# A change to a kernel

A Trainium2 kernel in Tile. Each change is traced through the code before it is run; then its result is given, and at the end why.

## The inputs

From the reference program:

~~~python
D_MODEL = 1024
BATCH = 1
SEQ = 2048
DEPTH = 1
CHUNK = 64
MIX_WIDTH = D_MODEL
RET_WIDTH = MIX_WIDTH // 2
RWKV_WIDTH = MIX_WIDTH - RET_WIDTH
RET_HEADS = 4
RET_HEAD_DIM = RET_WIDTH // RET_HEADS
RWKV_HEAD_DIM = 64
RWKV_HEADS = RWKV_WIDTH // RWKV_HEAD_DIM
DECAY_LORA = 64
AAA_LORA = 64
GATE_LORA = 128
RWKV_COLS = 3 * RWKV_WIDTH + DECAY_LORA + AAA_LORA + GATE_LORA
IN_COLS = 4 * RET_WIDTH + RWKV_COLS
N_GROUPS = 4
EXPERTS_PER_GROUP = 8
N_EXPERTS = N_GROUPS * EXPERTS_PER_GROUP
TOP_K = 2
D_EXPERT = 512
MOE_BLOCK = 128
ROPE_BASE = 10000.0
NORM_EPS = 1e-6
RET_GN_EPS = 1e-5
RWKV_GN_EPS = 64e-5
kernel_name = 'hymba_retnet_rwkv7_hiermoe_block'
_drawn_inputs = setup_inputs
def setup_inputs(seed: int = 0) -> dict:
    key = jax.random.key(seed)
    ks = jax.random.split(key, 24)
    L, D = DEPTH, D_MODEL
    nrm = lambda k, shape, s: jax.random.normal(k, shape, jnp.float32) * s
    return {
        'x': nrm(ks[0], (BATCH, SEQ, D), 1.0),
        'norm1_gain': 1.0 + nrm(ks[1], (L, D), 0.02),
        'w_in': nrm(ks[2], (L, D, IN_COLS), D ** -0.5),
        'ret_gn_gain': 1.0 + nrm(ks[3], (L, RET_WIDTH), 0.02),
        'rwkv_mu': jax.random.uniform(ks[4], (L, RWKV_COLS), jnp.float32),
        'rwkv_w0': nrm(ks[5], (L, RWKV_WIDTH), 0.5) + 0.5,
        'rwkv_w_up': nrm(ks[6], (L, DECAY_LORA, RWKV_WIDTH), 0.5 * DECAY_LORA ** -0.5),
        'rwkv_a0': nrm(ks[7], (L, RWKV_WIDTH), 0.5),
        'rwkv_a_up': nrm(ks[8], (L, AAA_LORA, RWKV_WIDTH), 0.5 * AAA_LORA ** -0.5),
        'rwkv_g_up': nrm(ks[9], (L, GATE_LORA, RWKV_WIDTH), GATE_LORA ** -0.5),
        'rwkv_k_k': 0.85 + nrm(ks[10], (L, RWKV_WIDTH), 0.05),
        'rwkv_k_a': 1.0 + nrm(ks[11], (L, RWKV_WIDTH), 0.05),
        'rwkv_r_k': nrm(ks[12], (L, RWKV_HEADS, RWKV_HEAD_DIM), 0.1),
        'rwkv_gn_gain': 1.0 + nrm(ks[13], (L, RWKV_WIDTH), 0.02),
        'w_out': nrm(ks[14], (L, MIX_WIDTH, D), MIX_WIDTH ** -0.5),
        'norm2_gain': 1.0 + nrm(ks[15], (L, D), 0.02),
        'w_route_group': nrm(ks[16], (L, D, N_GROUPS), D ** -0.5),
        'b_route_group': nrm(ks[17], (L, N_GROUPS), 0.01),
        'w_route_expert': nrm(ks[18], (L, D, N_EXPERTS), D ** -0.5),
        'b_route_expert': nrm(ks[19], (L, N_EXPERTS), 0.01),
        'w_gate': nrm(ks[20], (L, N_EXPERTS, D, D_EXPERT), D ** -0.5),
        'w_up': nrm(ks[21], (L, N_EXPERTS, D, D_EXPERT), D ** -0.5),
        'w_down': nrm(ks[22], (L, N_EXPERTS, D_EXPERT, D), D_EXPERT ** -0.5),
        'final_norm_gain': 1.0 + nrm(ks[23], (D,), 0.02),
    }
def setup_inputs(seed=0):
    import zlib
    import numpy as np
    out = dict(_drawn_inputs(seed))
    spreads = {}
    factors = {'ret_gn_gain': 13.111,
     'rwkv_k_k': 24.046,
     'rwkv_gn_gain': 14.589,
     'b_route_group': 24.42,
     'b_route_expert': 14.198,
     'final_norm_gain': 8.472,
     'norm2_gain': 4.261}
    for name, (base, spread) in spreads.items():
        noise = np.random.default_rng([zlib.crc32(name.encode()), seed]).standard_normal(out[name].shape)
        drawn = base * np.exp(spread * noise) if base else spread * noise
        out[name] = __import__('jax').numpy.asarray(drawn.astype(out[name].dtype))
    for name, factor in factors.items():
        out[name] = (out[name] * factor).astype(out[name].dtype)
    return out
~~~

## The kernel

This version passes the check below. Parts that the changes do not touch are left out, as marked.

~~~python
import math
from contextlib import ExitStack
import numpy as np
import concourse.bass as bass
import concourse.tile as tile
from concourse import mybir
F32 = mybir.dt.float32
F32R = mybir.dt.float32r
BF16 = mybir.dt.bfloat16
I32 = mybir.dt.int32
AF = mybir.ActivationFunctionType
ALU = mybir.AluOpType
AX = mybir.AxisListType
PSUM = bass.MemoryType.PSUM
DRAM = bass.MemoryType.DRAM
S = 2048
TS = 2176
D = 1024
G = 512
NG = S // G
SG = 256
C0 = math.exp(-0.5)
ADL, ADB, NXS = (0, 1), 0, 2
YB, TB, HB = (2, 1), 1, 13
PRI, PRW, PRF, PRC, PRO = 2000, 10000, 6000, 10000, 0
PB = (2,) * 6 + (1,) * 4
XPL = (1, 3, 5)
NAH = 0
NFS = 6
FB = (2, 2, 2, 2, 2, 2, 2, 1, 1)
NRAW, NSP = 7, ((4, 0, 0), (4, 0, 0), (4, 0, 0))
SPLITS = ("av ap av vp", "av ap av av", "av ap av vp")
PRP, PRQ, PRN, PRA, PRM, PRT = 2000, 7000, 8, 6, 0, 0
RSC = 128.0 ** -0.5
PC = {"mu": (0, 14), "w0": (14, 4), "a0": (18, 4), "k_k": (22, 4), "k_a": (26, 4), "r_k": (30, 4),
      "gn": (34, 4), "rgn": (38, 4)}
CC = {}
def _const_blob():
    p = np.arange(128)
    parts = []
    def add(name, a):
        a = np.asarray(a, np.float32).reshape(128, -1)
        off = sum(x.shape[1] for x in parts)
        CC[name] = (off, a.shape[1])
        parts.append(a)
    same = (p[:, None] // 64 == p[None, :] // 64).astype(np.float32)
    add("ident", np.eye(128))
# ... lines 48 to 58 left out
    for h in range(4):
        e = np.exp(lg[h] * np.abs(n - m))
        dm.append(np.where((m // 64) <= (n // 64), e, 0.0) * RSC)
    add("dmask", np.concatenate(dm, 1))
    add("qdec", np.stack([np.exp(lg[h] * (p + 1.0)) * RSC for h in range(4)], 1))
# ... lines 64 to 66 left out
def _xident():
    xi = np.zeros((4, 32, 8, 32), np.float32)
    for q in range(4):
        for r in range(8):
            xi[q, :, r, 4 * r + q] = 1.0
    return xi.reshape(128, 8, 32)
def _const_blob2():
    p = np.arange(128)
    off, parts = {}, []
    def add(name, a):
        a = np.asarray(a, np.float32)
        off[name] = (sum(x.shape[1] for x in parts), a.shape[1])
        parts.append(a)
    add("ident", np.eye(128))
    add("tris", (p[:, None] < p[None, :]))
# ... lines 82 to 89 left out
SPARE = np.tile((S + np.arange(TS) % 128).astype(np.float32).reshape(16, -1), (8, 1))
def _rope_tables():
    half = 64
    inv = np.float32(10000.0) ** (-(np.arange(half, dtype=np.float32)) / np.float32(half))
    inv = (10000.0 ** (-np.arange(half, dtype=np.float64) / half)).astype(np.float32)
    ang = (np.arange(S, dtype=np.float32)[None, :] * inv[:, None]).astype(np.float32)
    c, s = np.cos(ang.astype(np.float64)), np.sin(ang.astype(np.float64))
    return (np.concatenate([c, c], 0).astype(np.float32), np.concatenate([s, -s], 0).astype(np.float32))
def build(tc, A, out, dbg=None, phases=3):
    nc = tc.nc
    V, SC, GP, PE, SY = nc.vector, nc.scalar, nc.gpsimd, nc.tensor, nc.sync
    es = ExitStack()
    dram = es.enter_context(tc.tile_pool(name="dram", bufs=1, space=DRAM))
    pf_d = dram.tile([14, 128, S], F32, name="pf_d")
    mx_d = dram.tile([8, 128, S], F32, name="mx_d")
    h_d = dram.tile([S + 128, D], F32, name="h_d")
    xt_d = dram.tile([S, D], F32, name="xt_d")
    tab_d = dram.tile([32 * TS, 1], F32, name="tab_d")
    tw_d = dram.tile([32 * TS, 1], F32, name="tw_d")
    nl_d = dram.tile([16, 32, 32, 32], F32, name="nl_d")
    xl_d = dram.tile([16, 32, 32, 32], F32, name="xl_d")
    def mk(lab):
        if dbg is not None:
            dbg.setdefault("marks", []).append((lab, int(nc.get_next_instruction_name()[2:])))
    def mm(o, l, r, start=True, stop=True):
        PE.matmul(o, l, r, start=start, stop=stop)
    def rsqrt(pool, v, n, tag):
        y = pool.tile([128, n], F32, name=f"rs_y{n}", tag=f"rsy{n}")
        t = pool.tile([128, n], F32, name=f"rs_t{n}", tag=f"rst{n}")
        hx = pool.tile([128, n], F32, name=f"rs_h{n}", tag=f"rsh{n}")
        V.tensor_scalar(y.bitcast(I32), v.bitcast(I32), 1, None, op0=ALU.arith_shift_right)
        V.tensor_scalar(y.bitcast(I32), y.bitcast(I32), -1.0, float(0x5F3759DF), op0=ALU.mult, op1=ALU.add)
        V.tensor_scalar(hx, v, -0.5, None, op0=ALU.mult)
        for _ in range(3):
            V.tensor_tensor(t, y, y, op=ALU.mult)
            V.tensor_tensor(t, t, hx, op=ALU.mult)
            V.scalar_tensor_tensor(y, t, 1.5, y, op0=ALU.add, op1=ALU.mult)
        return y
    def split_w(hl, raw):
        SC.copy(hl[:, 0], raw)
        V.tensor_tensor(hl[:, 1], raw, hl[:, 0].bitcast(F32), op=ALU.subtract)
    def split_ps(ps, dst_h, dst_l):
        SC.copy(dst_h, ps)
        V.tensor_tensor(dst_l, ps, dst_h.bitcast(F32), op=ALU.subtract)
    rw, ga = ExitStack(), ExitStack()
    def opener(stack, side):
        return lambda n, b, **kw: stack.enter_context(tc.tile_pool(name=n, bufs=b, side=side, reuse_waits="tile", **kw))
    lp, gp = opener(rw, "left"), opener(ga, "right")
    tr, rp, sm, cp = lp("tr", 8), lp("rp", 1), lp("sm", 2), lp("cp", 1)
    pb, pr, py, pz = lp("pb", 2, space=PSUM), lp("pr", 1, space=PSUM), lp("py", 1, space=PSUM), lp("pz", 1, space=PSUM)
# ... lines 140 to 142 left out
    if True:
        cst = cp.tile([128, CST.shape[1]], F32, name="cst")
        SY.dma_start(cst, A["cst"])
        csg = gc.tile([128, CSG.shape[1]], F32, name="csg")
        SY.dma_start(csg, A["csg"])
        def cc(n, t=cst):
            o, w = CC[n]
            return t[:, o:o + w]
        ident, blk2, sel2, maskp = cc("ident"), cc("blk2"), cc("sel2"), cc("maskp")
        scanm, dmask, qdec, kdec = cc("scanm"), cc("dmask", csg), cc("qdec", csg), cc("kdec", csg)
        pcol = cp.tile([128, 42], F32, name="pcol")
        SY.dma_start(pcol, A["pcol"])
        def pcl(n, i):
            o, _ = PC[n]
            return pcol[:, o + i:o + i + 1]
        def pcr(n):
            o, w = PC[n]
            return pcol[:, o:o + w]
        pd = cp.tile([128, 14 + 4 * 4], F32, name="pd")
# ... lines 162 to 167 left out
        hrg = cp.tile([128, 4], F32, name="hrg")
        V.tensor_scalar(hrg, pcr("rgn"), 0.5, None, op0=ALU.mult)
        hrk = cp.tile([128, 4], F32, name="hrk")
        V.tensor_scalar(hrk, pcr("r_k"), 0.5, None, op0=ALU.mult)
        lw = cp.tile([128, 2, 512], F32, name="lw")
# ... lines 173 to 175 left out
        g1c = cp.tile([128, 8], F32, name="g1c")
        SY.dma_start(g1c, A["g1c"])
        prevc = cp.tile([128, 14], F32, name="prevc")
        V.memset(prevc, 0.0)
        epsn = cp.tile([128, 1], F32, name="epsn")
        V.memset(epsn, 1e-6)
        sbd = cp.tile([128, 4, 128], F32, name="sbd")
        V.memset(sbd, 0.0)
        srt = gc.tile([128, 4, 128], F32, name="srt")
        V.memset(srt, 0.0)
        inv_ = [cp.tile([128, 4, 2, 128], F32, name=f"inv{i}") for i in range(2)]
        for b_ in inv_:
            GP.memset(b_, 0.0)
        mbd = cp.tile([128, 4, 128], F32, name="mbd")
        GP.memset(mbd, 0.0)
        wbd = cp.tile([128, 4, 128], F32, name="wbd")
        GP.memset(wbd, 0.0)
        def soon():
            return tc.high_priority(offset=PRI)
        def wchunk(src):
            raw = wr.tile([128, 512], F32, name="wraw")
            SY.dma_start(raw, src)
            hl = wh.tile([128, 2, 512], F32R, name="whl")
            with soon():
                SC.copy(hl[:, 0], raw)
                V.tensor_tensor(hl[:, 1], raw, hl[:, 0].bitcast(F32), op=ALU.subtract)
            return hl
        def gemm_fm(i, nT):
            ps = pj.tile([128, 512], F32, name="pj")
            for kh in range(2):
                hl = wchunk(A["win"][i, :, kh * 512:(kh + 1) * 512])
                for k in range(4):
                    wa, wb = (hl[:, z, k * 128:(k + 1) * 128] for z in range(2))
                    n = nT[kh * 4 + k]
                    mm(ps, wa, n[:, 0], kh + k == 0, False)
                    mm(ps, wa, n[:, 1], False, False)
                    mm(ps, wb, n[:, 0], False, kh == 1 and k == 3)
            return ps
        def gemm_v(i, nT):
            ps = [pj.tile([128, 2, 256], F32, name="pj") for _ in range(2)]
            for kh in range(4):
                hl = wchunk(A["wv"][i, kh // 2, :, (kh % 2) * 512:(kh % 2 + 1) * 512])
                for q in range(2):
                    for z in range(2):
                        sl = slice((q * 2 + z) * 128, (q * 2 + z + 1) * 128)
                        for k in range(2):
                            wa, wb = (hl[:, y, k * 256:(k + 1) * 256] for y in range(2))
                            n = nT[kh * 2 + k]
                            mm(ps[q][:, z], n[:, 0, sl], wa, z + k + kh == 0, False)
# ... lines 225 to 227 left out
        XN = {}
        def norm_a(g):
            ss = sm.tile([128, 4, 2], F32, name="ss1")
            for tt in range(4):
                r0 = g * G + tt * 128
                if g == 0:
                    xr = ntp.tile([128, 2, 512], F32, name=f"nT{tt}")
                    SY.dma_start(xr.rearrange("p z c -> p (z c)"), A["x"][r0:r0 + 128, :])
                for hf in range(2):
                    if g == 0:
                        xt = xr[:, hf]
                    else:
                        xt = ev.tile([128, 512], F32, name="ev")
# ... lines 241 to 243 left out
            for k in range(8):
                xs.append(xp.tile([128, 512], F32, name=f"x{k}"))
                SY.dma_start(xs[k], A["xt"][k * 128:(k + 1) * 128, g * G:(g + 1) * G])
            v = sm.tile([128, 4], F32, name="v1")
# ... lines 248 to 250 left out
        def norm_b(g):
            (xs, rs), nT = XN.pop(g), []
            ps = pj.tile([128, 512], F32, name="pj")
            for tt in range(4):
                mm(ps[:, tt * 128:(tt + 1) * 128], rs[:, tt:tt + 1].to_broadcast([128, 128]), ident, tt == 0, tt == 3)
            rsb = ev.tile([128, 512], F32, name="ev")
            with soon():
                SC.copy(rsb, ps)
            for k in range(8):
                n = ntp.tile([128, 2, 512], F32R, name=f"nT{k}")
                with soon():
                    (GP if k in XPL else V).tensor_tensor(xs[k], xs[k], rsb, op=ALU.mult)
                    SC.activation(n[:, 0], xs[k], AF.Copy, scale=g1c[:, k:k + 1])
                    V.scalar_tensor_tensor(n[:, 1], xs[k], g1c[:, k:k + 1], n[:, 0].bitcast(F32),
                                           op0=ALU.mult, op1=ALU.subtract)
                nT.append(n)
            return nT
        def rwkv_proj(g, nT):
            for ti in (12, 13, 4, 5, 6, 7, 0, 1, 2, 3, 8, 9, 10, 11):
                ps = gemm_fm(12 + ti, nT)
                fo = ev.tile([128, 512], F32, name="ev")
# ... lines 272 to 279 left out
                elif ti == 13:
                    SC.activation(fo, fo, AF.Tanh, scale=0.5)
                    GP.tensor_scalar(fo, fo, 0.5, 0.5, op0=ALU.mult, op1=ALU.add)
                SY.dma_start(pf_d[ti, :, g * G:(g + 1) * G], fo)
        def head_center(y, nh, hd, eps, sq):
            y3 = y.rearrange("p (h d) -> p h d", h=nh)
            s1 = sm.tile([128, nh], F32, name=f"hs{nh}", tag=f"hs{nh}")
            V.tensor_reduce(s1, y3, axis=AX.X, op=ALU.add)
            V.tensor_scalar(s1, s1, -1.0 / hd, None, op0=ALU.mult)
            GP.tensor_tensor(y3, y3, s1[:, :, None].to_broadcast([128, nh, hd]), op=ALU.add)
            SC.activation(sq, y, AF.Square)
            v1 = sm.tile([128, nh], F32, name=f"hv{nh}", tag=f"hv{nh}")
            V.tensor_reduce(v1, sq.rearrange("p (h d) -> p h d", h=nh), axis=AX.X, op=ALU.add)
            V.tensor_scalar(v1, v1, 1.0 / hd, eps, op0=ALU.mult, op1=ALU.add)
            rs = rsqrt(sm, v1, nh, "hn")
            GP.tensor_tensor(y3, y3, rs[:, :, None].to_broadcast([128, nh, hd]), op=ALU.mult)
        ST, FN = {}, {}
        def rwkv_prep(u):
            t0 = u * 128
            mk(f'prep{u}')
            ar = rp.tile([128, 4, 2, 128], F32, name="ar", bufs=2)
            pt = rp.tile([128, 4, 2, 2, 128], F32, name="pt", bufs=2)
            bkt = rp.tile([128, 2, 512], F32, name="bkt", bufs=2)
            uv = rp.tile([128, 2, 512], F32, name="uv", bufs=2)
            bon = rp.tile([128, 4, 128], F32, name="bon", bufs=3)
            wc = rp.tile([128, 4, 2], F32, name="wc", bufs=2)
            def tmp(tag="tr", **kw):
                return tr.tile([128, 512], F32, name=tag, tag=tag, **kw)
            f3 = lambda x: x.rearrange("p (f t) -> p f t", f=4)
            c8 = lambda x: x.rearrange("p (c t) -> p c t", t=64)
            lo = tr.tile([128, 128], F32, name="lo", bufs=1)
            lg = tr.tile([128, 128], F32, name="lg", bufs=3)
# ... lines 312 to 316 left out
            psw = pb.tile([128, 4, 128], F32, name="pb")
            for i in range(4):
                mm(psw[:, i], lw[0:64, 0, i * 128:(i + 1) * 128], lo[0:64], i == 0, i == 3)
            psa = pb.tile([128, 4, 128], F32, name="pb")
# ... lines 321 to 334 left out
            pss = pb.tile([128, 8], F32, name="pb")
            for i in range(4):
                mm(pss, f3(kk2)[:, i], sel2[:, i * 8:(i + 1) * 8], i == 0, i == 3)
            inv8 = sm.tile([128, 8], F32, name="inv8")
# ... lines 339 to 341 left out
            psi = pb.tile([128, 4, 128], F32, name="pb")
# ... lines 343 to 350 left out
            bk = tr.tile([128, 8, 128], F32, name="bk", bufs=1)
# ... lines 352 to 364 left out
            psb = pb.tile([128, 4, 128], F32, name="pb")
            mm(psb.rearrange("p f t -> p (f t)"), blk2, rt)
            V.tensor_tensor(bon, psb, f3(vt), op=ALU.mult)
            psv = pb.tile([128, 512], F32, name="pb")
# ... lines 369 to 377 left out
            for i in range(0, 4, 2):
                for h in range(2):
                    hs = slice(h * 64, h * 64 + 64)
                    psp = pb.tile([128, 4, 128], F32, name="pb")
# ... lines 382 to 387 left out
                pst = pb.tile([128, 2, 2, 128], F32, name="pb")
# ... lines 389 to 397 left out
            ln = rp.tile([128, 32, 32], F32, name="ln")
            xl = rp.tile([128, 8, 32], F32, name="xl")
            tm = rp.tile([128, 80], F32, name="tm")
# ... lines 401 to 412 left out
        def rwkv_inv(u):
# ... lines 414 to 417 left out
            t1s = rp.tile([128, 4, 32], F32, name="t1s")
            t2s = rp.tile([128, 4, 32], F32, name="t2s")
# ... lines 420 to 427 left out
            ps = py.tile([128, 3, 4, 32], F32, name="psi")
# ... lines 429 to 440 left out
        def rwkv_chain(u):
# ... lines 442 to 444 left out
            for c in range(2):
                psr = pr.tile([128, 8, 64], F32, name="psr")
# ... lines 447 to 450 left out
                rs_ = rp.tile([128, 4, 64], F32, name="rs_")
# ... lines 452 to 454 left out
                if c == 0:
                    yt = tr.tile([128, 512], F32, name="yt", bufs=2)
                SC.copy(yt[c * 64:c * 64 + 64], psr[64:128].rearrange("p h v -> p (h v)"))
                psu = pz.tile([128, 4, 64], F32, name="psz")
# ... lines 459 to 463 left out
                pss_ = pz.tile([128, 4, 128], F32, name="psz")
# ... lines 465 to 470 left out
                psy = [q.tile([128, 4, 64], F32, name=n)[0:64] for q, n in ((pz, "psz"), (pr, "psr"))]
# ... lines 472 to 478 left out
        def rwkv_fin(u):
# ... lines 480 to 483 left out
            head_center(yt, 8, 64, 64e-5, py.tile([128, 512], F32, name="psi"))
            psn = py.tile([128, 4, 128], F32, name="psi")
# ... lines 486 to 490 left out
            psg = py.tile([128, 4, 128], F32, name="psi")
# ... lines 492 to 495 left out
        VT = {}
        def ret_head(g, h, nT, cs_t, sn_t):
            def rope(ps, nm):
                t1 = rk.tile([128, 512], F32, name=nm)
                t_2 = ev.tile([128, 512], F32, name="ev")
                with soon():
                    V.tensor_tensor(t1, ps, cs_t, op=ALU.mult)
                    V.tensor_tensor(t_2[0:64], ps[64:128], sn_t[64:128], op=ALU.mult)
                    V.tensor_tensor(t_2[64:128], ps[0:64], sn_t[0:64], op=ALU.mult)
                GP.tensor_tensor(t1, t1, t_2, op=ALU.add)
                return t1
            kT = rope(gemm_fm(4 + h, nT), "kT")
            qT = rope(gemm_fm(h, nT), "qT")
            gs = rk.tile([128, 512], F32, name="gs")
# ... lines 510 to 513 left out
            if h % 2 == 0:
                vtm = gc.tile([128, 4, 256], F32, name="vtm")
# ... lines 516 to 524 left out
        def core(g, h, kT, qT, gs, vtm):
# ... lines 526 to 528 left out
            pst = pk.tile([128, 4, 128], F32, name=pkn)
            for b in range(4):
                PE.transpose(pst[:, b], kT[:, b * 128:(b + 1) * 128], ident)
            ktm = rc.tile([128, 4, 128], F32, name="rc")
            SC.activation(ktm, pst, AF.Copy, scale=kdec[:, h:h + 1])
            pss = pk.tile([128, 4, 128], F32, name=pkn)
# ... lines 535 to 537 left out
            sT = rc.tile([128, 4, 128], F32, name="rc")
            V.tensor_tensor(sT, pss, dmask[:, None, h * 128:(h + 1) * 128].to_broadcast([128, 4, 128]), op=ALU.mult)
            psk = pk.tile([128, 4, 128], F32, name=pkn)
            for b in range(4):
                mm(psk[:, b], ktm[:, b], vtm[:, b, vs], b == 0, b == 3)
            sb = rc.tile([128, 4, 128], F32, name="rc")
# ... lines 544 to 547 left out
            psy = pk.tile([128, 512], F32, name=pkn)
# ... lines 549 to 551 left out
            y = rc.tile([128, 512], F32, name="rc")
            SC.activation(y, psy, AF.Copy, scale=qdec[:, h:h + 1])
            psy = pk.tile([128, 512], F32, name=pkn)
# ... lines 555 to 557 left out
            head_center(y, 4, 128, 1e-5, pk.tile([128, 512], F32, name=pkn))
            psn = pk.tile([128, 512], F32, name=pkn)
            for b in range(4):
                PE.transpose(psn[:, b * 128:(b + 1) * 128], y[:, b * 128:(b + 1) * 128], ident)
            mo = rc.tile([128, 512], F32, name="rc")
# ... lines 563 to 565 left out
        for g in range(NG):
# ... lines 567 to 590 left out
            cs_t = gc.tile([128, 512], F32, name="cs_t")
            sn_t = gc.tile([128, 512], F32, name="sn_t")
# ... lines 593 to 602 left out
    rwp, tpp, accl = lp("rwp", NRAW), lp("tpp", 2, space=PSUM), lp("accl", 3, space=PSUM)
    k2, s2, accr = kp("k2", 1), kp("s2", 2), kp("accr", 3, space=PSUM)
    mrp, wop7, wop, hxp, xhp, mtp = gp("mrp", 2), gp("wop7", 1), gp("wop", 1), gp("hxp", 3), gp("xhp", 2), gp("mtp", 2)
    if True:
        ct = k2.tile([128, CST2.shape[1]], F32, name="ct")
# ... lines 608 to 611 left out
        g2b = k2.tile([128, D], F32, name="g2b")
        SY.dma_start(g2b, A["g2"].broadcast_to([128, D]))
        wrt = k2.tile([128, 8, 36], F32, name="wrt")
        SY.dma_start(wrt, A["wr"])
        brt = k2.tile([128, 36], F32, name="brt")
        SY.dma_start(brt, A["br"].broadcast_to([128, 36]))
        wgt = k2.tile([128, 16, 2], F32, name="wgt")
        base = k2.tile([128, 32], F32, name="base")
        V.tensor_copy(base, eoff)
        g2c = k2.tile([128, 8], F32, name="g2c")
        SY.dma_start(g2c, A["g2c"])
        V.tensor_tensor(wrt, wrt, g2c[:, :, None].to_broadcast([128, 8, 36]), op=ALU.mult)
        fill = hxp.tile([128, 2, TS // 16], F32, name="w4")
        GP.memset(fill[:, 1], 0.0)
        SY.dma_start(fill[:, 0], A["spare"])
        for z, d in enumerate((tab_d, tw_d)):
# ... lines 628 to 630 left out
        wo = [(wop7 if k == 7 else wop).tile([128, 2, 1024], F32R, name=f"wo{k}") for k in range(8)]
        for k in range(7, -1, -1):
            for hf in range(2):
                raw = mrp.tile([128, 512], F32, name="mraw")
# ... lines 635 to 637 left out
        def w4(t):
            return rwp.tile([128, D], F32, name="raw") if t >= PRN else hxp.tile([128, D], F32, name="w4")
        def tile2(t):
            r0 = t * 128
            mT = []
            for z in range(1, -1, -1):
                raw = mrp.tile([128, 512], F32, name="mraw").rearrange("p (k t) -> p k t", k=4)
                SY.dma_start(raw, mx_d[z * 4:z * 4 + 4, :, r0:r0 + 128].rearrange("k p t -> p k t"))
                m = mtp.tile([128, 2, 4, 128], F32R, name="mT")
# ... lines 647 to 650 left out
            ps = [accr.tile([128, 512], F32, name="acc") for _ in range(2)]
# ... lines 652 to 663 left out
        def post(tiles):
            t0, n = tiles[0][0], len(tiles)
            ss = s2.tile([128, 2, 2], F32, name="ss")[:, 0:n]
            psl = tpp.tile([128, n, 36], F32, name="tp")
            for q, (t, hx) in enumerate(tiles):
                xT = []
                for hf in range(2):
                    ps = accl.tile([128, 4, 128], F32, name="acc") if t >= PRA else tpp.tile([128, 4, 128], F32, name="tp")
                    for k in range(4):
                        PE.transpose(ps[:, k], hx[:, (hf * 4 + k) * 128:(hf * 4 + k + 1) * 128], ident)
                    xT.append(xhp.tile([128, 4, 128], F32, name="xh"))
                    SC.copy(xT[hf], ps)
                for hf in range(2):
                    sq = xhp.tile([128, 512], BF16, name="sq", bufs=1)
                    SC.activation(sq, hx[:, hf * 512:(hf + 1) * 512], AF.Square, accum_out=ss[:, q, hf:hf + 1])
                SY.dma_start(h_d[t * 128:(t + 1) * 128, :], hx)
                for k in range(8):
                    mm(psl[:, q], xT[k // 4][:, k % 4], wrt[:, k], q + k == 0, q == n - 1 and k == 7)
            def sm_(nm, *shape, dt=F32, **kw):
                return s2.tile([128, 2, *shape], dt, name=nm, **kw)[:, 0:n]
            def over(x, m):
                return x[:, :, None].to_broadcast([128, n, m])
            def row(x, m):
                return x[:, None, :].to_broadcast([128, n, m])
# ... lines 688 to 694 left out
            def first(val, m_, iot, nm):
                m = sm_(nm + "m")
                V.tensor_reduce(m, val, axis=AX.X, op=ALU.max)
                eq = sm_(nm + "e", m_)
                V.tensor_tensor(eq, val, over(m, m_), op=ALU.is_equal)
                V.scalar_tensor_tensor(eq, eq, -64.0, row(iot, m_), op0=ALU.mult, op1=ALU.add)
                i = sm_(nm + "i")
                V.tensor_reduce(i, eq, axis=AX.X, op=ALU.min)
                V.tensor_tensor(eq, eq, over(i, m_), op=ALU.is_equal)
                return m, eq
# ... lines 705 to 717 left out
            oh = s2.tile([128, 2, 2, 32], F32, name="oh", bufs=1)[:, :, 0:n]
# ... lines 719 to 723 left out
            psc = tpp.tile([128, n + 1, 32], F32, name="tp")
            for q in range(n + 1):
                for i in range(min(q + 1, n)):
                    mm(psc[:, q], tris if i == q else ones, os_[:, i], q == 0, q == n and i == n - 1)
            ps_ = sm_("ps", 32, bufs=1)
            V.tensor_tensor(ps_, psc[:, 0:n], row(base, 32), op=ALU.add)
            V.tensor_tensor(base, base, psc[:, n], op=ALU.add)
            sl = s2.tile([128, 2, 2], F32, name="sl")[:, :, 0:n]
# ... lines 732 to 734 left out
            si = s2.tile([128, 2, 2], I32, name="si")[:, :, 0:n]
            V.tensor_copy(si, sl)
            for q in range(n):
                for j in range(2):
                    GP.indirect_dma_start(out=tab_d, out_offset=bass.IndirectOffsetOnAxis(ap=si[:, j, q:q + 1], axis=0),
                                          in_=tokv[:, t0 + q:t0 + q + 1], in_offset=None)
            ge = sm_("ge", 4)
# ... lines 742 to 752 left out
            for q in range(n):
                for j in range(2):
                    GP.indirect_dma_start(out=tw_d, out_offset=bass.IndirectOffsetOnAxis(ap=si[:, j, q:q + 1], axis=0),
                                          in_=wgt[:, t0 + q, j:j + 1], in_offset=None)
            for q, (t, hx) in enumerate(tiles):
# ... lines 758 to 760 left out
        for n in PB:
            tiles = []
            for _ in range(n):
                mk(f"wout{t}")
                tiles.append((t, tile2(t)))
                t += 1
            PEND.append(tiles)
            if len(PEND) > 1:
                mk(f"post{PEND[0][0][0]}")
                with tc.high_priority(offset=PRP):
                    post(PEND.pop(0))
        ET = mybir.EngineType
        MS = {ET.PE, ET.Activation, ET.DVE, ET.Pool}
        mk("post15")
        first = ExitStack()
        first.enter_context(tc.manual_schedule(engines={ET.DVE}))
        with tc.high_priority(offset=PRP):
            post(PEND.pop(0))
        wo_.close()
        gp = opener(p2, "right")
        hlp = lp("hlp", HB)
        xbp, hdp, htp, yop, xtp, tmp = gp("xbp", 1), gp("hdp", 1), gp("htp", 2), gp("yop", 2), gp("xtp", 2), gp("tmp", TB)
        xbs = [xbp.tile([128 - 64 * i, D], F32, name=f"xb{i}") for i in range(2)]
        hd1 = xbp.tile([64, 512], F32, name="hd1")
        for t in (*xbs, hd1):
            GP.memset(t, 0.0)
        zr = xbp.tile([128, 512], BF16, name="zr")
        GP.memset(zr, 0.0)
        RAW, LD = [], []
        def raw_load(src):
            raw = rwp.tile([128, D], F32, name="raw")
            ld = SY.dma_start(raw.rearrange("p (k c) -> p k c", k=src.shape[1]) if len(src.shape) == 3 else raw, src)
            if LD:
                tc.add_manual_dep(ld.ins, LD.pop().ins.name, mybir.DependencyInfo(
                    mybir.DependencyClass.Sync, mybir.DependencyReason.DATA))
            RAW.append(raw)
        def chunk(hi, lo):
            raw = RAW.pop(0)
            hl = hlp.tile([128, 2, 1024], F32R, name="hl")
            (SC.copy if hi is SC else hi.tensor_copy)(hl[:, 0], raw)
            lo.tensor_tensor(hl[:, 1], raw, hl[:, 0].bitcast(F32), op=ALU.subtract)
            return hl
        SPL = [[(V if a == "v" else SC, GP if b == "p" else V) for a, b in p.split()] for p in SPLITS]
        def stage_src(st):
            e, w = st
            if w < 2:
                src = A["wg" if w == 0 else "wu"][e]
                return [src[c * 256:(c + 1) * 256, :].rearrange("(k p) c -> p k c", p=128) for c in range(4)]
            return [A["wd"][e][c * 128:(c + 1) * 128, :] for c in range(4)]
        stages = [(0, 0), (0, 1)]
        for e in range(1, 32):
            stages += [(e, 0), (e, 1), (e - 1, 2)]
        stages.append((31, 2))
        SRC = [(si, c, s_) for si, st in enumerate(stages) for c, s_ in enumerate(stage_src(st))]
        CH = {si: [] for si in range(len(stages))}
        NL = [0, 0]
        def loads(n):
            while NL[0] < min(n, len(SRC)):
                raw_load(SRC[NL[0]][2])
                NL[0] += 1
        def splits(n, first=False):
            for _ in range(n):
                if NL[1] < len(SRC):
                    si, c, _s = SRC[NL[1]]
                    CH[si].append(chunk(*((SC, V) if first else SPL[stages[si][1]][c])))
                    NL[1] += 1
                    if not first:
                        loads(NL[1] + NRAW)
        loads(NRAW)
        splits(NFS, True)
        first.close()
        mk("tab")
        tb, tw = ([k2.tile([32, 128 - 64 * b], F32, name=f"{n}{b}") for b in range(2)] for n in ("tb", "tw"))
# ... lines 834 to 836 left out
        def turned(x, dt, nm):
            n, m = x.shape
            ps = tpp.tile([m, n], F32, name="tp")
            PE.transpose(ps, x, ident[0:n, 0:n])
            y = k2.tile([m, n], dt, name=nm)
            V.tensor_copy(y, ps)
            return y
        ti = [turned(tb[b], I32, f"ti{b}") for b in range(2)]
        ws = [turned(tw[b], F32, f"ws{b}") for b in range(2)]
        cnt = k2.tile([1, 4, 32], F32, name="cnt")
# ... lines 847 to 852 left out
        cni = k2.tile([1, 3, 32], I32, name="cni")
        V.tensor_copy(cni, cnt[:, 1:4])
        anyf = k2.tile([1, 1], F32, name="anyf")
        V.tensor_reduce(anyf, cnt[:, 3], axis=AX.X, op=ALU.add)
        anyi = k2.tile([1, 1], I32, name="anyi")
        V.tensor_copy(anyi, anyf)
        ET = mybir.EngineType
        TP, XT, FL = [tpp.tile([128, 512], F32, name="tp") for _ in range(2)], {}, {}
        for p_ in TP:
            V.memset(p_, 0.0)
        def tp():
            TP.reverse()
            return TP[0]
        def flag(eng, e):
            if (eng, e) not in FL:
                FL[eng, e] = eng.value_load(cni[0:1, 0, e:e + 1], min_val=0, max_val=1)
            return FL[eng, e]
        def more(eng, e):
            return tc.Switch({ET.PE if eng is PE else ET.Pool: flag(eng, e)}, n=2)
        def gather(b, e):
            def go():
                return GP.indirect_dma_start(out=xbs[b], out_offset=None, in_=xt_d,
                                             in_offset=bass.IndirectOffsetOnAxis(ap=ti[b][:, e:e + 1], axis=0),
                                             bounds_check=S - 1, oob_is_err=False)
            if b == 0:
                return go()
            for arm in more(GP, e):
                if arm == 1:
                    go()
        def idle(ps):
            mm(ps[:, 0:8], zr[:, 0:128], zr[:, 0:8])
        def turn(e, hf):
            if hf == 0:
                XT[0, e] = xtp.tile([128, 2, 8, 128], F32R, name="xT0", bufs=2)
            xT = XT[0, e]
            ps = tp().rearrange("p (k t) -> p k t", k=4)
            hs = slice(hf * 4, hf * 4 + 4)
            for k in range(4):
                PE.transpose(ps[:, k], xbs[0][:, (hf * 4 + k) * 128:(hf * 4 + k + 1) * 128], ident)
            split_ps(ps, xT[:, 0, hs], xT[:, 1, hs])
        def turn64(src, n, e, nm, pool, **kw):
            xT = pool.tile([128, n, 128], F32R, name=nm, **kw)
            p0 = tp()
            ps = p0.rearrange("p (k t) -> p k t", t=64)[:, 0:n]
            for arm in more(PE, e):
                if arm == 1:
                    for k in range(n):
                        PE.transpose(ps[:, k], src[:, k * 128:(k + 1) * 128], ident[0:64, 0:64])
                else:
                    idle(p0)
            split_ps(ps, xT[:, :, 0:64], xT[:, :, 64:128])
            return xT
        def turn1(e):
            XT[1, e] = turn64(xbs[1], 8, e, "xT1", xtp, bufs=1)
            if e + 1 < 32:
                gather(1, e + 1)
        PS, HT, HD = {}, {}, []
        def pair(ps, lhs, hl, wa_of, nk):
            for k in range(nk):
                wa, wb = wa_of(hl, k)
                if k == 0:
                    mm(ps, lhs[:, k], wa, True, False)
                mm(ps[0:64], lhs[:, k, 0:64], wb, False, False)
                if k:
                    mm(ps, lhs[:, k], wa, False, k == nk - 1)
        def w_in(hl, k):
            return (hl[k // 2][:, z, (k % 2) * 512:(k % 2 + 1) * 512] for z in range(2))
        def w_dn(n):
            return lambda hl, k: (hl[k][:, z, n * 512:(n + 1) * 512] for z in range(2))
        def mms(st, hl, pss, half):
            e, w = st
            n = 4 if w < 2 else 2
            for k in range(half * n, half * n + n):
                first, last = k == 0, k == 2 * n - 1
                if w < 2:
                    wa, wb = w_in(hl, k)
                    xT = XT[0, e]
                    mm(pss[0], xT[:, 0, k], wa, first, False)
                    mm(pss[0], xT[:, 1, k], wa, False, False)
                    mm(pss[0], xT[:, 0, k], wb, False, last)
                else:
                    hT = HT[2 * e]
                    for n_ in range(2):
                        wa, wb = w_dn(n_)(hl, k)
                        mm(pss[n_], hT[:, 0, k], wa, first, False)
                        mm(pss[n_], hT[:, 1, k], wa, False, False)
                        mm(pss[n_], hT[:, 0, k], wb, False, last)
        def mms64(st, hl, pss):
            e, w = st
            if w < 2:
                pair(pss[0], XT[1, e], hl, w_in, 8)
            else:
                for n in range(2):
                    pair(pss[n], HT[2 * e + 1], hl, w_dn(n), 4)
        def rows64(ps, dst, w=None):
            t = tmp.tile([64, 512], F32, name="lo64")
            SC.copy(t, ps[64:128])
            if w is None:
                V.tensor_tensor(dst, ps[0:64], t, op=ALU.add)
            else:
                V.tensor_tensor(t, ps[0:64], t, op=ALU.add)
                SC.activation(dst, t, AF.Copy, scale=w)
        GT = {}
        def gate(i):
            pg = PS.pop((i, 0))[0]
            if i % 2 == 0:
                hd = hdp.tile([128, 512], F32, name="hd0")
                SC.activation(hd, pg, AF.Silu)
            else:
                hd = hd1
                rows64(pg, hd)
                SC.activation(hd, hd, AF.Silu)
            GT[i] = hd
        def hidden(i):
            hd, pu = GT.pop(i), PS.pop((i, 1))[0]
            if i % 2 == 0:
                V.tensor_tensor(hd, hd, pu, op=ALU.mult)
            else:
                up = tmp.tile([64, 512], F32, name="up")
                rows64(pu, up)
                V.tensor_tensor(hd, hd, up, op=ALU.mult)
            HD.append((i, hd))
        def hidden_turn(i, hd):
            if i % 2 == 0:
                ps = tp().rearrange("p (k t) -> p k t", k=4)
                for k in range(4):
                    PE.transpose(ps[:, k], hd[:, k * 128:(k + 1) * 128], ident)
                HT[i] = htp.tile([128, 2, 4, 128], F32R, name="hT0")
                split_ps(ps, HT[i][:, 0], HT[i][:, 1])
            else:
                HT[i] = turn64(hd, 4, i // 2, "hT1", htp)
        def result(i):
            e, b = divmod(i, 2)
            pn = PS.pop((i, 2))
            yo = yop.tile([64 if b else 128, D], F32, name=f"yo{b}", bufs=YB[b])
            for n in range(2):
                o, w = yo[:, n * 512:(n + 1) * 512], ws[b][:, e:e + 1]
                if b:
                    rows64(pn[n], o, w)
                else:
                    SC.activation(o, pn[n], AF.Copy, scale=w)
            ADD.append((SI[0] + ADL[b], b, e, yo))
        def add_result(b, e, yo):
            if b == 0:
                add_rows(yo, ti[0][:, e:e + 1])
            else:
                for arm in more(GP, e):
                    if arm == 1:
                        add_rows(yo, ti[1][:, e:e + 1])
        def add_rows(y, idx):
            GP.indirect_dma_start(out=h_d, out_offset=bass.IndirectOffsetOnAxis(ap=idx, axis=0), in_=y, in_offset=None,
                                  bounds_check=S + 127, compute_op=ALU.add)
        ADD, SI = [], [0]
        def evict(st):
            e, w = st
            for b in range(2):
                i = 2 * e + b
                if w == 0:
                    gate(i)
                if w == 1:
                    hidden(i)
                if w == 2:
                    result(i)
                    HT.pop(i)
        mk("moe")
        g0 = gather(0, 0)
        gather(1, 0)
        LD.append(g0)
        loads(NL[1] + NRAW)
        for hf in range(2):
            turn(0, hf)
        gather(0, 1)
        turn1(0)
        AL, na = [accl.tile([128, 512], F32, name="acc") for _ in range(3)], 0
        for p_ in AL:
            V.memset(p_, 0.0)
        with tc.manual_schedule(engines=MS):
            def adds(si):
                while ADD and ADD[0][0] <= si:
                    add_result(*ADD.pop(0)[1:])
            for si, st in enumerate(stages):
                SI[0] = si
                e, w = st
                if si:
                    evict(stages[si - 1])
                if si == len(stages) - 4:
                    gfb = k2.tile([128, D], F32, name="gfb", tag="g2b")
                    SC.dma_start(gfb, A["gf"].broadcast_to([128, D]))
                hl = CH.pop(si)
                nps = 2 if w == 2 else 1
                PS[(2 * e, w)] = [accr.tile([128, 512], F32, name="acc") for _ in range(nps)]
                PS[(2 * e + 1, w)] = [AL[(na + i) % 3] for i in range(nps)]
                na += nps
                n0, n1, n2 = NSP[w]
                n0 += si < NXS
                if ADB:
                    adds(si)
                splits(n0)
                if not ADB:
                    adds(si)
                for half in range(2):
                    mms(st, hl, PS[(2 * e, w)], half)
                    if w == 1 and e + 1 < 32:
                        turn(e + 1, half)
                    elif w == 2 and half and e < 30:
                        turn1(e + 2)
                    elif HD:
                        hidden_turn(*HD.pop(0))
                    if si == 2 and half:
                        turn1(1)
                    splits(n1 if half == 0 else n2)
                if w == 1 and e + 2 < 32:
                    gather(0, e + 2)
                pz_ = PS[(2 * e + 1, w)]
                for arm in more(PE, e):
                    if arm == 1:
                        mms64(st, hl, pz_)
                    else:
                        for p_ in pz_:
                            idle(p_)
            evict(stages[-1])
            adds(len(stages) + 9)
        mk("over")
        nov = nc.values_load(anyi[0:1, 0:1], min_val=0, max_val=32)
        with tc.If(nov > 0):
            with tc.For_i(0, 32, 1) as e:
                nb = nc.values_load(cni[0:1, 2, bass.ds(e, 1)], min_val=0, max_val=15)
                with tc.For_i(0, nb, 1) as j:
                    tc_ = s2.tile([128, 2], F32, name="tc_")
                    for z, d in enumerate((tab_d, tw_d)):
                        SY.dma_start(tc_[:, z:z + 1], d[bass.ds(e * TS + j * 128 + 192, 128), :])
                    to = s2.tile([128, 1], I32, name="to")
                    V.tensor_copy(to, tc_[:, 0:1])
                    xb = xbs[0]
                    GP.indirect_dma_start(out=xb, out_offset=None, in_=xt_d,
                                          in_offset=bass.IndirectOffsetOnAxis(ap=to, axis=0),
                                          bounds_check=S - 1, oob_is_err=False)
                    xT = xtp.tile([128, 8, 128], F32, name="xT1", bufs=1)
                    for hf in range(2):
                        ps = tp().rearrange("p (k t) -> p k t", k=4)
                        for k in range(4):
                            PE.transpose(ps[:, k], xb[:, (hf * 4 + k) * 128:(hf * 4 + k + 1) * 128], ident)
                        V.tensor_copy(xT[:, hf * 4:hf * 4 + 4], ps)
                    pgu = [accr.tile([128, 512], F32, name="acc") for _ in range(2)]
                    for m, wn in enumerate(("wg", "wu")):
                        for k in range(8):
                            w = xtp.tile([128, 2, 8, 128], F32, name="xT0").rearrange("p z k t -> p (z k t)")[:, 0:512]
                            SY.dma_start(w, A[wn][bass.ds(e, 1), k * 128:(k + 1) * 128, :].rearrange("o p c -> (o p) c"))
                            mm(pgu[m], xT[:, k], w, k == 0, k == 7)
                    hd = hdp.tile([128, 512], F32, name="hd0")
                    SC.activation(hd, pgu[0], AF.Silu)
                    V.tensor_tensor(hd, hd, pgu[1], op=ALU.mult)
                    ps = tp().rearrange("p (k t) -> p k t", k=4)
                    for k in range(4):
                        PE.transpose(ps[:, k], hd[:, k * 128:(k + 1) * 128], ident)
                    hT = htp.tile([128, 4, 128], F32, name="hT1")
                    V.tensor_copy(hT, ps)
                    py_ = AL[0:2]
                    for k in range(4):
                        w = xtp.tile([128, 2, 8, 128], F32, name="xT0").rearrange("p z k t -> p (z k t)")[:, 0:D]
# ... lines 1113 to 1115 left out
                    yo = yop.tile([128, D], F32, name="yo0")
                    for n in range(2):
                        V.tensor_scalar(yo[:, n * 512:(n + 1) * 512], py_[n], tc_[:, 1:2], None, op0=ALU.mult)
                    add_rows(yo, to)
        mk("fin")
        t0 = 0
        for NB in FB:
            ss = s2.tile([128, NB], F32, name=f"ssf{NB}")
            HF = []
            for i in range(NB):
                t = t0 + i
                ht = hlp.tile([128, 2, D], F32, name="hl")
                HF.append(ht[:, 0])
                SY.dma_start(HF[i], h_d[t * 128:(t + 1) * 128, :])
                SC.activation(ht[:, 1], HF[i], AF.Square, accum_out=ss[:, i:i + 1])
# ... lines 1131 to 1136 left out
            t0 += NB
        if dbg is not None:
            for k, dr in (("mx", mx_d), ("h", h_d), ("pf", pf_d)):
                if k in dbg:
# ... lines 1141 to 1164 left out
def kernel(**inputs):
# ... lines 1166 to 1170 left out
    for name, a in prepare(inputs).items():
        arrays[f"in_{name}_dram"] = a
        aps[name] = nc.dram_tensor(f"in_{name}_dram", a.shape, mybir.dt.from_np(a.dtype), kind="ExternalInput").ap()
    out = nc.dram_tensor("out_0_dram", (S, D), F32, kind="ExternalOutput").ap()
# ... lines 1175 to 1179 left out
~~~

## The check

Each version is built for the chip and then run in the instruction-level simulator with its race detector on. The run must end, and the outputs must be finite and agree with the reference within bounds. A version can fail by a data race, a semaphore race, a deadlock, NaN or inf, wrong values, a read of memory that it has not written, or a refusal by the build. The simulator fills memory that was never written with NaN and refuses most reads of bytes that still belong to an earlier tile. Tile gives a tile its slot at its first write; tiles of one tag take their slots in the order in which the code first writes them, while other ready work may be reordered; a deadlock over slots is found when the kernel is built.

## Change 1, to the kernel above

~~~diff
--- before.py
+++ after.py
@@ -20,15 +20,15 @@
 NG = S // G
 SG = 256
 C0 = math.exp(-0.5)
-ADL, ADB, NXS = (0, 1), 0, 2
-YB, TB, HB = (2, 1), 1, 13
+ADL, ADB, NXS = (0, 1), 0, 0
+YB, TB, HB = (2, 2), 2, 11
 PRI, PRW, PRF, PRC, PRO = 2000, 10000, 6000, 10000, 0
 PB = (2,) * 6 + (1,) * 4
 XPL = (1, 3, 5)
 NAH = 0
 NFS = 6
 FB = (2, 2, 2, 2, 2, 2, 2, 1, 1)
-NRAW, NSP = 7, ((4, 0, 0), (4, 0, 0), (4, 0, 0))
+NRAW, NSP = 8, ((4, 0, 0), (4, 0, 0), (4, 0, 0))
 SPLITS = ("av ap av vp", "av ap av av", "av ap av vp")
 PRP, PRQ, PRN, PRA, PRM, PRT = 2000, 7000, 8, 6, 0, 0
 RSC = 128.0 ** -0.5
@@ -867,8 +867,9 @@
             if (eng, e) not in FL:
                 FL[eng, e] = eng.value_load(cni[0:1, 0, e:e + 1], min_val=0, max_val=1)
             return FL[eng, e]
-        def more(eng, e):
-            return tc.Switch({ET.PE if eng is PE else ET.Pool: flag(eng, e)}, n=2)
+        ENG = {PE: ET.PE, SC: ET.Activation, V: ET.DVE, GP: ET.Pool}
+        def more(e, *engs):
+            return tc.Switch({ENG[x]: flag(x, e) for x in engs}, n=2)
         def gather(b, e):
             def go():
                 return GP.indirect_dma_start(out=xbs[b], out_offset=None, in_=xt_d,
@@ -876,7 +877,7 @@
                                              bounds_check=S - 1, oob_is_err=False)
             if b == 0:
                 return go()
-            for arm in more(GP, e):
+            for arm in more(e, GP):
                 if arm == 1:
                     go()
         def idle(ps):
@@ -894,13 +895,13 @@
             xT = pool.tile([128, n, 128], F32R, name=nm, **kw)
             p0 = tp()
             ps = p0.rearrange("p (k t) -> p k t", t=64)[:, 0:n]
-            for arm in more(PE, e):
+            for arm in more(e, PE, SC, V):
                 if arm == 1:
                     for k in range(n):
                         PE.transpose(ps[:, k], src[:, k * 128:(k + 1) * 128], ident[0:64, 0:64])
+                    split_ps(ps, xT[:, :, 0:64], xT[:, :, 64:128])
                 else:
                     idle(p0)
-            split_ps(ps, xT[:, :, 0:64], xT[:, :, 64:128])
             return xT
         def turn1(e):
             XT[1, e] = turn64(xbs[1], 8, e, "xT1", xtp, bufs=1)
@@ -953,25 +954,24 @@
                 V.tensor_tensor(t, ps[0:64], t, op=ALU.add)
                 SC.activation(dst, t, AF.Copy, scale=w)
         GT = {}
-        def gate(i):
-            pg = PS.pop((i, 0))[0]
-            if i % 2 == 0:
-                hd = hdp.tile([128, 512], F32, name="hd0")
-                SC.activation(hd, pg, AF.Silu)
+        def gate(e, b):
+            pg = PS.pop((2 * e + b, 0))[0]
+            if b == 0:
+                GT[e] = hdp.tile([128, 512], F32, name="hd0")
+                SC.activation(GT[e], pg, AF.Silu)
             else:
-                hd = hd1
-                rows64(pg, hd)
-                SC.activation(hd, hd, AF.Silu)
-            GT[i] = hd
-        def hidden(i):
-            hd, pu = GT.pop(i), PS.pop((i, 1))[0]
-            if i % 2 == 0:
+                rows64(pg, hd1)
+                SC.activation(hd1, hd1, AF.Silu)
+        def hidden(e, b):
+            pu = PS.pop((2 * e + b, 1))[0]
+            if b == 0:
+                hd = GT.pop(e)
                 V.tensor_tensor(hd, hd, pu, op=ALU.mult)
+                HD.append((2 * e, hd))
             else:
                 up = tmp.tile([64, 512], F32, name="up")
                 rows64(pu, up)
-                V.tensor_tensor(hd, hd, up, op=ALU.mult)
-            HD.append((i, hd))
+                V.tensor_tensor(hd1, hd1, up, op=ALU.mult)
         def hidden_turn(i, hd):
             if i % 2 == 0:
                 ps = tp().rearrange("p (k t) -> p k t", k=4)
@@ -981,9 +981,8 @@
                 split_ps(ps, HT[i][:, 0], HT[i][:, 1])
             else:
                 HT[i] = turn64(hd, 4, i // 2, "hT1", htp)
-        def result(i):
-            e, b = divmod(i, 2)
-            pn = PS.pop((i, 2))
+        def result(e, b):
+            pn = PS.pop((2 * e + b, 2))
             yo = yop.tile([64 if b else 128, D], F32, name=f"yo{b}", bufs=YB[b])
             for n in range(2):
                 o, w = yo[:, n * 512:(n + 1) * 512], ws[b][:, e:e + 1]
@@ -991,12 +990,13 @@
                     rows64(pn[n], o, w)
                 else:
                     SC.activation(o, pn[n], AF.Copy, scale=w)
-            ADD.append((SI[0] + ADL[b], b, e, yo))
+            HT.pop(2 * e + b)
+            return yo
         def add_result(b, e, yo):
             if b == 0:
                 add_rows(yo, ti[0][:, e:e + 1])
             else:
-                for arm in more(GP, e):
+                for arm in more(e, GP):
                     if arm == 1:
                         add_rows(yo, ti[1][:, e:e + 1])
         def add_rows(y, idx):
@@ -1005,15 +1005,23 @@
         ADD, SI = [], [0]
         def evict(st):
             e, w = st
-            for b in range(2):
-                i = 2 * e + b
-                if w == 0:
-                    gate(i)
-                if w == 1:
-                    hidden(i)
-                if w == 2:
-                    result(i)
-                    HT.pop(i)
+            r = (gate, hidden, result)[w](e, 0)
+            if w == 2:
+                ADD.append((SI[0] + ADL[0], 0, e, r))
+        def rest(st, hl):
+            e, w = st
+            pz_ = PS[2 * e + 1, w]
+            for arm in more(e, PE, SC, V):
+                if arm == 1:
+                    mms64(st, hl, pz_)
+                    r = (gate, hidden, result)[w](e, 1)
+                else:
+                    for p_ in pz_:
+                        idle(p_)
+            if w == 1:
+                HD.append((2 * e + 1, hd1))
+            if w == 2:
+                ADD.append((SI[0] + ADL[1], 1, e, r))
         mk("moe")
         g0 = gather(0, 0)
         gather(1, 0)
@@ -1045,11 +1053,11 @@
                 na += nps
                 n0, n1, n2 = NSP[w]
                 n0 += si < NXS
-                if ADB:
-                    adds(si)
                 splits(n0)
-                if not ADB:
-                    adds(si)
+                if si:
+                    rest(stages[si - 1], HLP)
+                HLP = hl
+                adds(si)
                 for half in range(2):
                     mms(st, hl, PS[(2 * e, w)], half)
                     if w == 1 and e + 1 < 32:
@@ -1063,14 +1071,8 @@
                     splits(n1 if half == 0 else n2)
                 if w == 1 and e + 2 < 32:
                     gather(0, e + 2)
-                pz_ = PS[(2 * e + 1, w)]
-                for arm in more(PE, e):
-                    if arm == 1:
-                        mms64(st, hl, pz_)
-                    else:
-                        for p_ in pz_:
-                            idle(p_)
             evict(stages[-1])
+            rest(stages[-1], HLP)
             adds(len(stages) + 9)
         mk("over")
         nov = nc.values_load(anyi[0:1, 0:1], min_val=0, max_val=32)
~~~

### Trace

1. The hunks in order.
   - Constants: `NXS` 2→0, `YB` (2,1)→(2,2), `TB` 1→2, `HB` 13→11, `NRAW` 7→8. These touch the pools of tags `hl`, `raw`, `yo1`, `lo64` and `up`.
   - `more(e, *engs)`: one Switch may now span several engines, with a flag register each.
   - `gather`, `add_result`: new call form, still Pool only.
   - `turn64`: the Switch spans PE, ACT and DVE, and `split_ps` moves into arm 1 (tags `xT1`, `hT1`).
   - `gate`, `hidden`, `result`: take (e, b); the b=1 halves use `hd1`, `lo64`, `up`, `yo1`.
   - `evict`: b=0 only. New `rest`: the 64-row matmuls and the b=1 eviction in one three-engine Switch, on the `AL` banks.
   - Loop: `rest(stages[si - 1], HLP)` after `splits(n0)`; the PE Switch at the stage end goes; one more `rest` after the loop.

2. Space. `hl` is [128, 2, 1024] of 4 bytes, 8 KiB a slot, so two fewer slots give back 16 KiB. `raw` adds 4 KiB, `yo1` 4 KiB, and `lo64` and `up` 2 KiB each, 12 KiB in all. The net is 4 KiB less at the end, though `rwp` opens earlier with 4 KiB more. The earlier total cannot be formed from the printed lines. No growth in the expert phase gives cause for a refusal.

3. New names. `HLP = hl` is set in trip 0 after `if si:`, so trip 1 reads a set name. `r` is set in arm 1 while the arms are traced, before `ADD.append`. `PS.pop((2 * e + b, ...))` runs once, in arm 1, and `pz_` is taken before it. `rest` removes its own key with b=1 and `evict` the even one. For w=0, `GT[e]` is made at trip si+1 and popped by `hidden(e, 0)` at the next, for instance (0,0) at si=1 and (0,1) at si=2. No name is missing.

4. Could arm 0 leave something unwritten that is read? `xT1`, `hT1` and `yo1` are now written only when the flag is 1. Their readers are `mms64` inside `rest` arm 1 and `add_rows` inside `add_result` arm 1, under the flag of the same e, read from the same `cni[0:1, 0, e:e + 1]`. `hd1` is memset before the loop, and `turn64` reads it only in arm 1. The `AL` banks are memset and `idle` writes them. Every read is under the same flag as its write.

5. Order of the 64-row values. `xT1` has bufs=1. `turn1(1)` comes at si=2 half 1, and `rest` of stage 1 = (0,1), the last reader of `XT[1, 0]`, at the start of si=2. A middle trip: si=4 is (0,2); `rest` of (1,1) precedes `turn1(2)` in half 1. `hd1`: at si=2 HD gets (0, hd) and (1, hd1), and both halves turn them; the next gate write into `hd1` is in `rest` of (1,0) at si=3. At the end, stage (30,2) has e=30, not below 30, so both halves pop HD, and `HT[63]` exists before `rest` of (31,2). This order holds.

6. `AL` banks rotate by `na` modulo 3. Stage 0 uses bank 0, stage 1 bank 1, (1,0) bank 2, (1,1) bank 0, (0,2) banks 1 and 2. Bank 0 is evicted in `rest` of stage 0 at si=1, before stage 3's matmuls at si=4. Bank 1 is evicted at si=2, before stage 4's at si=5. Tile orders accesses within a bank. Closed by program order.

7. The `hl` slots. Is there a slot for each chunk at the point where `splits` writes it? `splits(NFS, True)` makes chunks 0–5. Trip si=0: n0 = 4, chunks 6–9, so 10 slots are in use of 11. Nothing from stage 0 is released then: `mms` reads chunks 0–3, and `mms64` reads them too, but now in `rest` at si=1.

8. Trip si=1: `evict` of the even half, then `splits(n0)` with chunks 10–13, and only then `rest(stages[0], HLP)`. Chunk 10 takes the eleventh slot. Chunk 11 needs the slot of chunk 0, and chunk 0 still has a reader, `pair(pss[0], XT[1, e], hl, w_in, 8)` inside `rest`, later in the code. At that point chunks 0–10 are all live. The old code issued that Switch at the end of stage 0, before chunks of stage 1 were split, and its 13 slots held 0–12 with chunk 13 taking the slot of chunk 0 after all its readers in the code order.

9. A middle trip has the same shape. At trip si the splits make chunks 6+4si to 9+4si, needing slots of 4si−5 to 4si−2. The first is from stage si−2 and free. The other three are from stage si−1, whose `rest` follows.

10. Could the later reader run first? PE alone has nothing in trip 1 before `rest`, so its matmuls do not need chunk 11. However, the loop is under `tc.manual_schedule(engines=MS)` with PE, Activation, DVE and Pool, so each of these keeps code order. Chunk 11 belongs to stage 2, with w=0, whose pieces are "av ap av vp"; its number within the stage is 3 (chunks 8–11), "vp". Its first write is `V.tensor_copy`, on DVE, with Pool for the low half. That copy stands ahead of the `rest` Switch in DVE's order.

11. The Switch of `rest` is `more(e, PE, SC, V)`: it holds the PE matmuls and, in the same arm, DVE and ACT work (`rows64` in `gate`). A conditional block is scheduled as one discrete unit that nothing outside interleaves with. The unit includes DVE, so it cannot be placed before the DVE copy of chunk 11. That copy cannot be placed before chunk 0 is released, and the release depends on the matmuls inside the unit. The circle is: copy of chunk 11 → slot of chunk 0 → `rest` unit → copy of chunk 11. A PE-only Switch, as removed, would not contain DVE.

12. Remaining places. `raw` with eight slots only loosens loads. Pool `adds(si)` come after `rest` and read `yo` of earlier trips or of this one. In `turn64`, the new arm writes `xT1` after its previous reader by step 5. The final phase needs two `hl` tiles a batch at most, out of 11.

13. Weighing. Dataflow and flags agree, and the space total shrinks. The single fault is the slot order of `hl`: 14 chunks are asked for before chunk 0's last reader, with 11 slots, and it is met at si=1 independent of data. It is softened only if the builder splits a three-engine Switch per engine, which the printed lines do not show. The forecast is a deadlock over slots, found when the kernel is built.

Verdict before the run: it deadlocks (chance of passing: 23 in 100).

### Result

The version deadlocked.

~~~text
DeadlockException: Deadlock detected!
Tile hl_15920 (needed by I-15921, InstTensorCopy from kernel.py::800) is waiting for a slot of tag 'hl' (without tag= or offset=, a tile's tag is its name) of pool 'hlp' (bufs=11); all of that tag's slots are held by hl_15690, hl_15693, hl_15696, hl_15699, hl_15702, hl_15705, hl_15868, hl_15873, hl_15878, hl_15883, hl_15915.
Tile raw_15923 (needed by I-15924, InstDMACopy from kernel.py::792) is waiting for a slot of tag 'raw' (without tag= or offset=, a tile's tag is its name) of pool 'rwp' (bufs=8); all of that tag's slots are held by raw_15784, raw_15786, raw_15788, raw_15871, raw_15876, raw_15881, raw_15886, raw_15918.
If the tiles on a line above must be live at the same time, raise bufs= for their tag or give some of them another tag.
  line 1177, in kernel: with _tile.TileContext(nc, schedule_with_timeline_sim=True) as tc:
~~~

## Trying a fix

Steps 8 to 11 found it: `hl_15920` is chunk 11, and the eleven holders are chunks 0–10. `raw_15923`, load 19, only waits behind chunk 11's copy. Chunk 0's last reader, `rest`, must precede `splits(n0)`; three more slots of `hl` would cost 24 KiB.

~~~diff
--- before.py
+++ after.py
@@ -1054,8 +1054,8 @@
                 n0, n1, n2 = NSP[w]
                 n0 += si < NXS
-                splits(n0)
                 if si:
                     rest(stages[si - 1], HLP)
                 HLP = hl
+                splits(n0)
                 adds(si)
                 for half in range(2):
~~~

Trip si now splits chunks 6+4si to 9+4si after `rest` of stage si−1 has released everything through chunk 4si−1, so at most ten chunks are live afterwards and eleven slots suffice. `mms` still finds its chunks split in earlier trips. No space is added. The remaining risk is a fault hidden until now in tiles first written inside an arm, such as `xT1`, `lo64` or `yo1`; their slots and flags agree in code order. Chance of passing: 77 in 100.

The patched version passed the check.

The run confirms that running `rest` before `splits(n0)` cures the deadlock with `HB` still 11; the patched version was not run on a chip. The change keeps its three-engine Switch. The patch gives up the code-order lead of four splits over `rest`, though the first of the four would have had a slot there. Raising `HB` to 14 is untested, and the printed lines tell that the space does not allow it by itself: `rwp`, `hlp` and the pools opened after `wo_.close()` would alone take 213 KiB a partition, against about 208 KiB.

## Why change 1 failed

The rule comes from the check's text: an `hl` tile gets its slot at its first write. The write waits until the last reader of the tile whose slot it needs has been placed. When that reader in turn cannot be placed before the write, here because its Switch also holds DVE work that stands after the write in the code and `manual_schedule` keeps DVE in code order, neither can go first. A later reader that is free to go first makes no circle.

The earlier passing kernel was protected by its PE-only Switch at the end of stage 0, ahead of trip 1's splits, and by its 13 slots.

On a chip. The build stops while the instructions are being ordered, so no program exists and nothing reaches a chip.

The trace in hindsight. The forecast was right. Steps 7 to 9 decided it by the slot count, and steps 10 and 11 by naming DVE; 6 + 4 + 4 = 14 chunks against 11 slots recounts correctly.

Step 8 is false in "before chunks of stage 1 were split": in the old code chunks 4 and 5 were split before the loop and 6 and 7 in trip 0, ahead of that Switch.

Steps 10 and 11 rested on a guess, since the printed lines define neither `manual_schedule` nor how a Switch over several engines is placed. The first result shows that nothing softened the fault, which was step 13's doubt: the build stopped. It agrees with the guess but does not show the builder's rule. The patched version then passed, so no second fault stood behind this one in the check.

To carry over. When a change moves the last reader of a rotating tile behind the writes of later tiles of that tag, count the tiles held or asked for before that reader against `bufs`. If they are too many, check whether the reader, or the block that holds it, must stay behind the new write, for instance because both use an engine that keeps code order.
